# A change to a kernel

A Trainium2 kernel in raw Bass. Each change is traced through the code before it is run; then its result is given, and at the end why.

## The inputs

From the reference program:

~~~python
D_MODEL = 1024
BATCH = 1
SEQ = 512
DEPTH = 1
MEM_LEN = 256
MIX_WIDTH = D_MODEL
GDN_HEADS = 4
GDN_HEAD_DIM = 128
GDN_WIDTH = GDN_HEADS * GDN_HEAD_DIM
CFM_WIDTH = MIX_WIDTH - GDN_WIDTH
GDN_SHORT_CONV = 4
CHUNK = 64
CFM_KERNEL = 31
XATTN_HEADS = 4
XATTN_HEAD_DIM = D_MODEL // XATTN_HEADS
D_FF = 2816
FFN_CONV = 3
EPS = 1e-6
IN_COLS = 4 * GDN_WIDTH + 2 * GDN_HEADS + 2 * CFM_WIDTH
DEPTH_2 = 2
N_A_LAYERS = DEPTH_2 // 2
N_B_LAYERS = DEPTH_2 - N_A_LAYERS
RET_HEADS = 4
RET_QK_DIM = 256
RET_V_DIM = 512
RET_WIDTH = RET_HEADS * RET_V_DIM
RET_QK_WIDTH = RET_HEADS * RET_QK_DIM
RET_CHUNK = 128
ROPE_BASE = 10000.0
SB_HEADS = 8
SB_QK_DIM = 128
SB_V_DIM = 256
SB_QK_WIDTH = SB_HEADS * SB_QK_DIM
SB_WIDTH = SB_HEADS * SB_V_DIM
SB_BLOCK = 128
_drawn_inputs = setup_inputs
def setup_inputs(seed=0):
    out = dict(first_inputs(seed))
    for name, value in second_inputs(seed + 1).items():
        if name != "x":
            out[name + "_2"] = value
    return out
def setup_inputs(seed=0):
    import zlib
    import numpy as np
    out = dict(_drawn_inputs(seed))
    spreads = {}
    factors = {'cfm_ln_b': 3.114,
     'ffn_conv_b': 2.749,
     'ret_norm_post_2': 5.823,
     'kv_norm_2': 6.609,
     'sb_norm_pre_2': 6.175,
     'sb_norm_post_2': 6.991}
    for name, (base, spread) in spreads.items():
        noise = np.random.default_rng([zlib.crc32(name.encode()), seed]).standard_normal(out[name].shape)
        drawn = base * np.exp(spread * noise) if base else spread * noise
        out[name] = __import__('jax').numpy.asarray(drawn.astype(out[name].dtype))
    for name, factor in factors.items():
        out[name] = (out[name] * factor).astype(out[name].dtype)
    return out
~~~

## The kernel

This version passes the check below. Parts that the changes do not touch are left out, as marked.

~~~python
from contextlib import ExitStack
import numpy as np
import concourse.bass as bass
from concourse import mybir
F32 = mybir.dt.float32
F32R = mybir.dt.float32r
ALU = mybir.AluOpType
ACT = mybir.ActivationFunctionType
AXX = mybir.AxisListType.X
T = 512
NB = 4
EPS = 1e-6
# ... lines 13 to 38 left out
    def wait_ge(self, sem, value):
        if self.had.get(sem.name, 0) < value:
            self.had[sem.name] = value
            self.e.wait_ge(sem, value)
class Dry:
    def __init__(self):
        self.n = 0
    def wait_ge(self, *a, **k):
        return self
    def then_inc(self, *a, **k):
        return self
    matmul = transpose = activation = tensor_tensor = tensor_scalar = scalar_tensor_tensor = wait_ge
    tensor_copy = tensor_reduce = reciprocal = bn_stats = bn_aggr = memset = dma_start = wait_ge
# ... lines 52 to 54 left out
        self.both = first, last
# ... lines 56 to 111 left out
def program(nc, A, out):
    root = ExitStack()
    with root:
# ... lines 115 to 133 left out
        RC = alloc(root, "rc", [128, 16])
# ... lines 135 to 148 left out
        with ExitStack() as ph:
# ... lines 150 to 162 left out
            SMV = alloc(ph, "smv", [128, 160])
# ... lines 164 to 225 left out
        ab = SMV[:, 0:32].rearrange("p (b c) -> p b c", c=8)
        def sv(i, n=16):
            return SMV[:, 32 + i * 16:32 + i * 16 + n]
        def sv3(i):
            return sv(i).rearrange("p (b h) -> p b h", h=4)
# ... lines 231 to 260 left out
        def by_head(i, p):
            return sv3(i)[:, :, 2 * p:2 * p + 2].rearrange("p b h -> p h b")
# ... lines 263 to 278 left out
        wabh, wabl, lgt, lgp, dcv, dca = (
            sig(n) for n in ("wab_hi", "wab_lo", "logit_sbuf", "logit_ps", "decay_vec", "decay_act"))
        vtp, vts = sig("v_tok_ps"), sig("v_tok")
        gmm, gdv, gac, ggp = (sig(n) for n in ("gdn_ps", "gdn_vec", "gdn_act", "gdn_pool"))
# ... lines 283 to 293 left out
        signals = [d_prm, d_prs, xsum, d_cst, d_wab, d_mem, d_cm, d_ch, d_cs, d_dd, d_sb, *d_x, *d_h, *d_w, hi, lo, used, xh, xl,
                   x2h, x2l, sq, sa, cs, ms, pw, dg, rw, rb, hs, zero, hvp, yr, cv, cva, wabh, wabl, lgt, lgp, dcv, dca, vtp, vts,
                   gmm, gdv, gac, ggp, memh, meml, memq, mems, glv, gla, tpd, tpa, tpp, kmv, vma, gtv, gta, lnv, lna, lnp,
# ... lines 297 to 347 left out
        def tensor_program(e):
# ... lines 349 to 363 left out
            def beat():
                bg.tick()
                fg.tick()
                side.tick()
# ... lines 368 to 477 left out
            t.then_inc(*lgp("ab"))
# ... lines 479 to 482 left out
            def logits():
# ... lines 484 to 488 left out
                rel[7] = [(dcv, "ab")]
                yield
            def decay():
                yield
                pe.wait_ge(*dcv["g"])
# ... lines 494 to 496 left out
                one(b[:, 16:32], BLK, sv(1), False, True).then_inc(*gmm("cum"))
                rel[6] = [(dcv, "cum")]
                yield
                b = bank(6)
                pe.wait_ge(*dcv["cum"])
                e.transpose(b[0:16, 0:128], sv(3), IDN[:]).then_inc(*gmm("g16"))
                rel[6] = [(dcv, "g16")]
                yield
                for p in range(2):
                    for h in range(2):
                        b = bank(6 + h)
                        pe.wait_ge(*dcv["g16"])
# ... lines 509 to 512 left out
                        t.then_inc(*gmm(("grow", p, h)))
                        rel[6 + h] = [(dcv, ("diff", p, h)), (dca, ("ea", p, h))]
                    yield
                yield
            def chain(p):
# ... lines 518 to 526 left out
                t.then_inc(*gmm((p, "kk")))
# ... lines 528 to 544 left out
                t.then_inc(*gmm((p, "qk")))
# ... lines 546 to 552 left out
                t.then_inc(*gmm((p, "tl")))
                rel[A_] = [(gac, (p, "tl", 0))]
                yield
                for n_ in range(5):
# ... lines 557 to 563 left out
                    t.then_inc(*gmm((p, "lt", n_)))
# ... lines 565 to 573 left out
                    t.then_inc(*gmm((p, "tt", n_)))
                    rel[B_] = [(gdv, (p, "tt", n_ + 1))]
                    if n_ < 4:
# ... lines 577 to 581 left out
                        t.then_inc(*gmm((p, "tx", n_)))
                        rel[A_] = [(gac, (p, "tl", n_ + 1))]
                    yield
                for h in range(2):
# ... lines 586 to 589 left out
                    t.then_inc(*gmm((p, "keys", h)))
                    rel[KBANK[p][h]] = [(gdv, (p, "keys", h))]
                yield
                for h in range(2):
# ... lines 594 to 602 left out
                    t.then_inc(*gmm((p, "u", h)))
                    rel[KBANK[p][h]] = [(gac, (p, "u", h))]
                yield
                for par in range(2):
# ... lines 607 to 614 left out
                    t.then_inc(*gmm((p, "w", par)))
# ... lines 616 to 619 left out
                for n in range(8):
# ... lines 621 to 627 left out
                    t.then_inc(*gmm((p, "ws", n)))
# ... lines 629 to 634 left out
                    if n < 7:
# ... lines 636 to 639 left out
                        t.then_inc(*gmm((p, "kv", n)))
# ... lines 641 to 645 left out
                    t.then_inc(*gmm((p, "o", n)))
# ... lines 647 to 1052 left out
        def scalar_program(e):
# ... lines 1054 to 1056 left out
            def beat(n=1):
                for _ in range(n):
                    bg.tick()
                    fg.tick()
                    side.tick()
                    gp.tick()
            def ahead(n):
                while st["hi"] < min(n, NS):
                    j = st["hi"]
                    ac.wait_ge(*d_w[j % NRAW][j])
                    if j >= NSPL:
                        ac.wait_ge(*used[j - NSPL])
                    e.activation(SH[j % NSPL][:], RAW[j % NRAW][:], ACT.Copy).then_inc(*hi(j))
                    st["hi"] += 1
            def square(key, dst, src, *after):
                for w in after:
                    ac.wait_ge(*w)
                e.activation(dst, src, ACT.Square).then_inc(*sq(key))
            def y_square(b, k, src, *after):
                if k == 0 and b > 1:
                    ac.wait_ge(*rw[("h", b - 1)])
                if k == 3:
                    ac.wait_ge(*sa[("y", b, 1)])
                square(("y", b, k), SQ[(k - 1) % 2][:] if k else SA[:], src, *after)
            def y_half_square(b, k, hf, src, *after):
                if hf:
                    ac.wait_ge(*(sa[("y", b, k)] if k < 7 and b < 5 else cs[("y", b, 0)]))
                else:
                    ac.wait_ge(*sa[("y", b, 3 if k < 6 else 2)])
                square(("y", b, k, hf), half(SQ, k % 4), src, *after)
            def y_rstd(b, hf):
                ac.wait_ge(*zero["eps"])
                ac.wait_ge(*cs[("y", b, hf)])
                if b > 1:
                    ac.wait_ge(*yv[("y", b - 1, "n", 7, 1)])
                e.activation(YR[:, TH[hf]], PS[7][:, TH[hf]], ACT.Ln, scale=1.0 / 1024, bias=EPB[:]).then_inc(
                    *yr((b, hf, "ln")))
                ac.wait_ge(*yr[(b, hf, "ln")])
                e.activation(YR[:, TH[hf]], YR[:, TH[hf]], ACT.Exp, scale=-0.5).then_inc(*yr((b, hf)))
            def h_square(b, k, hf):
                if hf:
                    ac.wait_ge(*(sa if k in H_PAIR[b] else cs)[("h", b, k, 0)])
                ac.wait_ge(*hv[(b, k, hf)])
                square(("h", b, k, hf), hsq(k), H[:, k, TH[hf]])
            def tile_hi(b, k, hf, g, dst, s, key, free):
                ac.wait_ge(*hv[(b, k, hf)])
                ac.wait_ge(*free)
                e.activation(dst[:, k, TH[hf]], H[:, k, TH[hf]], ACT.Copy, scale=prm(g[0], g[1] + k)).then_inc(
                    *s((key, k, hf)))
            ac.wait_ge(*d_prm["prm"])
            e.preload_act_table_set("natural_log_exp_and_others")
            for k in range(8):
                ac.wait_ge(*d_x[k][k])
                e.activation(XH[:, k, :], xt(k), ACT.Copy, scale=prm("norm_g", k)).then_inc(*xh(("x", k)))
                for n in {0: (1,), 1: (2,), 3: (3,), 7: (4,)}.get(k, ()):
                    ahead(n)
                square(("x", k), xsq(k), xt(k))
            ac.wait_ge(*d_wab["wab"])
            e.activation(WABH[:], WAB, ACT.Copy).then_inc(*wabh(0))
            ac.wait_ge(*zero["eps"])
            ac.wait_ge(*cs["x"])
            e.activation(RB[:], PS[7][:], ACT.Ln, scale=1.0 / 1024, bias=EPB[:]).then_inc(*yr(("x", "ln")))
            ac.wait_ge(*yr[("x", "ln")])
            e.activation(RB[:], RB[:], ACT.Exp, scale=-0.5).then_inc(*yr("x"))
            ac.wait_ge(*d_prs["prs"])
            def conv_act(n):
                p, i = n // 6, n % 6
                tile = (i // 2) * 4 + 2 * p + i % 2
                dst = QKS[p][:, i, :] if i < 4 else hd(R2[p], i - 4)
                ac.wait_ge(*cv[(n, 3)])
                if p == 0:
                    ac.wait_ge(*xl[("x", 7)])
                e.activation(dst, CA[n % 2][:], ACT.Silu).then_inc(*cva(tile))
            def decay():
                yield
                ac.wait_ge(*dcv["cum"])
                e.activation(sv(5), sv(3), ACT.Exp).then_inc(*dca("eg"))
                ac.wait_ge(*dcv["rest"])
                e.activation(sv(7), sv(7), ACT.Exp).then_inc(*dca("ekd"))
                yield
# ... lines 1137 to 1143 stand in the diff
                    yield
                relu_exp(1)
                yield
            def relu_exp(p):
                ac.wait_ge(*dcv[("diff", p, 1)])
                e.activation(UA[p], UA[p], ACT.Relu, scale=-1.0).then_inc(*dca(("relu", p)))
                ac.wait_ge(*dca[("relu", p)])
                e.activation(UA[p], UA[p], ACT.Exp, scale=-1.0).then_inc(*dca(("dec", p)))
            def chain(p):
                QK = QKS[p]
                yield
                for h in range(2):
                    ac.wait_ge(*cva[2 * p + h])
                    e.activation(Q2[p][:, h, :], QK[:, h, :], ACT.Square, scale=QSCALE).then_inc(*gac((p, "sq", h)))
                yield
                for _ in range(4):
                    yield
                ac.wait_ge(*gmm[(p, "tl")])
                e.activation(UT[p], PS[KBANK[p][0]][:], ACT.Copy).then_inc(*gac((p, "tl", 0)))
                yield
                for n_ in range(5):
                    yield
                    if n_ < 4:
                        ac.wait_ge(*gmm[(p, "tx", n_)])
                        e.activation(UT[p], PS[KBANK[p][0]][:], ACT.Copy).then_inc(*gac((p, "tl", n_ + 1)))
                    yield
                yield
                for h in range(2):
                    ac.wait_ge(*gmm[(p, "u", h)])
                    e.activation(hd(R3[p], h), PS[KBANK[p][h]][:], ACT.Copy).then_inc(*gac((p, "u", h)))
                yield
                for par in range(2):
                    ac.wait_ge(*gmm[(p, "w", par)])
                    dst = R1[p].rearrange("p (g q c) -> p g q c", q=2, c=64)[:, :, par, :]
                    e.activation(dst, g3(PS[KBANK[p][par]][:]), ACT.Copy).then_inc(*gac((p, "w", par)))
                yield
                for _ in range(16):
                    yield
                for h in range(2):
                    ac.wait_ge(*gmm[(p, "o", 7)])
                    e.activation(QK[:, h, :], PS[6 + h][:], ACT.Copy).then_inc(*gac((p, "ot", h)))
            def mem():
                for k in range(8):
                    ac.wait_ge(*d_mem["mem"])
                    e.activation(MXH[:, k, :], mt(k), ACT.Copy, scale=prm("mem_g", k)).then_inc(*memh(("m", k)))
                    if k > 2:
                        ac.wait_ge(*mems[k - 2])
                    e.activation(MSQR[k % 2] if k else MSUM[:], mt(k), ACT.Square).then_inc(*memq(k))
                    yield
                for _ in range(3):
                    yield
            tmps = [KQ[:, 2, :], KQ[:, 3, :]]
            def taps_gp(c):
                for j in range(31):
                    w = prm("cw", c * 31 + j)
                    src = CP[:, c, 2 + j:2 + j + T]
                    ac.wait_ge(*glv[(c, "glu")])
                    if j == 0:
                        e.activation(ACC[:, c, :], src, ACT.Identity, scale=w, bias=prm("cb", c)).then_inc(*tpa((c, 0)))
                    else:
                        if j >= 3:
                            ac.wait_ge(*tpp[(c, j - 2)])
                        elif c == ON_GP[1]:
                            ac.wait_ge(*tpp[(ON_GP[0], 28 + j)])
                        if "switch" in gpb:
                            ac.wait_ge(*cva[11])
                        gpb[("tmp", c, j)], gpb["last"] = tmps[j % 2], (c, j)
                        e.activation(tmps[j % 2], src, ACT.Copy, scale=w).then_inc(*tpa((c, j)))
                    yield
            gpb.pop("switch", 0)
            ahead(7)
# ... lines 1215 to 1229 stand in the diff
            beat(3)
            ahead(10)
            bg.add(chain(0))
            def glu(c, j):
                beat(3)
                ahead(j + 5)
                if c == 0:
                    conv_act(4)
                    conv_act(5)
                ac.wait_ge(*glv[(c, "sg")])
                e.activation(VF[:], VF[:], ACT.Sigmoid).then_inc(*gla(c))
                beat(3)
                ahead(j + 6)
                if c in ON_GP:
                    gp.add(taps_gp(c))
            glu(0, 6)
            side.add(mem())
            glu(1, 8)
            for n in range(6, 12):
                beat(3)
                ahead(9 + n)
                conv_act(n)
                if n == 10:
                    fg.add(chain(1))
            gpb["switch"] = gpb["last"]
            tmps[:] = [CA[0][:], CA[1][:]]
            glu(2, 16)
            glu(3, 18)
            def cfm_norm():
                for _ in range(5):
                    yield
                for c in range(4):
                    ac.wait_ge(*lnv[("xc", c)])
                    if c < 2:
                        ac.wait_ge(*onp[(1, c)])
                    e.activation(CSQ[c][:], ACC[:, c, :], ACT.Square).then_inc(*lnq(c))
                for _ in range(4):
                    yield
                ac.wait_ge(*lnp["var"])
                e.activation(CRS, PS[5][:], ACT.Ln, scale=1.0 / 512, bias=EPB[:]).then_inc(*lna("ln"))
                ac.wait_ge(*lna["ln"])
                e.activation(CRS, CRS, ACT.Exp, scale=-0.5).then_inc(*lna("rs"))
                yield
            def cfm_tail(c):
                ac.wait_ge(*lnv[("sc", c)])
                e.activation(ACC[:, c, :], ACC[:, c, :], ACT.Silu, bias=prm("lb", c)).then_inc(*lna(c))
                ac.wait_ge(*lna[c])
                ac.wait_ge(*used[39])
                e.activation(X2H[:, 4 + c, :], ACC[:, c, :], ACT.Copy).then_inc(*x2h(("2mix", 4 + c)))
            def gdn_out(p):
                for h in range(2):
                    ac.wait_ge(*gac[(p, "ot", h)])
                    if p:
                        ac.wait_ge(*onp[(0, h)])
                    e.activation(SQ[h][:], QKS[p][:, h, :], ACT.Square).then_inc(*onq((p, "o", h)))
                for _ in range(3):
                    yield
                for h in range(2):
                    ac.wait_ge(*onp[(p, h)])
                    ac.wait_ge(*(onv[(0, "nrm", h)] if p else rw["mem"]))
                    e.activation(RS[h], PS[ONB[p][h]][:], ACT.Ln, scale=1.0 / 128, bias=EPQ[:]).then_inc(
                        *onq((p, "ln", h)))
                for h in range(2):
                    ac.wait_ge(*onq[(p, "ln", h)])
                    e.activation(RS[h], RS[h], ACT.Exp, scale=-0.5).then_inc(*onq((p, "rs", h)))
                for _ in range(2):
                    yield
            def head_hi(k):
                ac.wait_ge(*onv[(k // 2, "fin", k % 2)])
                e.activation(X2H[:, k, :], GT[:, k, :], ACT.Copy).then_inc(*x2h(("2mix", k)))
            def mem_v(cg, j):
                for tb in range(2):
                    ac.wait_ge(*used[j + 3 if tb else (j + 3, 0)])
                    ac.wait_ge(*onv[(0, "fin", 1)])
                    ac.wait_ge(*pw["mem"])
                    e.activation(VM[:, tb, cg * 512:cg * 512 + 512], PS[2 * cg + tb][:],
                                 ACT.Copy, scale=LNC[:, 2 + tb:3 + tb]).then_inc(*vma((cg, tb)))
            bg.drain()
            side.drain()
            for i, (kind, n) in enumerate(KEYS_GATES):
# ... lines 1310 to 1344 left out
            def y_first(y, b, m, j, bk, src_used=None):
                ac.wait_ge(*used[j])
                if b:
                    y_square(b, m, PS[bk][:])
                e.activation(Y[:, m, :], PS[bk][:], ACT.Copy).then_inc(*ya((y, m)))
# ... lines 1350 to 1392 left out
            def attend(h):
# ... lines 1394 to 1396 left out
                for u in range(2):
# ... lines 1398 to 1400 left out
                    for v in range(2):
                        tb = 2 * u + v
                        e.activation(Pm[:, tb, :], PS[4 + u][:, v * 256:v * 256 + 256], ACT.Exp, scale=1.0 / 16,
# ... lines 1404 to 1501 left out
            for h in range(4):
# ... lines 1503 to 1515 left out
                for tb in range(NB):
# ... lines 1517 to 1519 left out
                    e.activation(VH[:, tb, :], PS[RVB[h][tb]][:], ACT.Copy, scale=RC[:, tb:tb + 1]).then_inc(*rta(("v", h, tb)))
# ... lines 1521 to 1527 left out
                for tb in range(NB):
# ... lines 1529 to 1531 left out
                    e.activation(GR[:, tb, :], PS[tb][:], ACT.Silu, scale=RC[:, tb:tb + 1]).then_inc(*rta(("g", h, tb)))
# ... lines 1533 to 1553 left out
            def weights(p, h):
# ... lines 1555 to 1579 left out
                e.activation(F, F, ACT.Exp, scale=-1.0).then_inc(*sta(("exp", p, h)))
# ... lines 1581 to 1588 left out
                for s in range(NB):
                    n, o = (4 - s) * 128, SOFF[s]
                    ac.wait_ge(*stv[("c", p, h, s)])
                    e.activation(ZHS[h][:, o:o + n], ZZ[:, o:o + n], ACT.Exp)
                    e.activation(ZZ[:, o:o + n], ZZ[:, o:o + n], ACT.Exp).then_inc(*sta(("w", p, h, s)))
# ... lines 1594 to 1622 left out
            for p in range(4):
# ... lines 1624 to 1632 left out
                        beat(2)
                        ahead(j + i + 5)
                    while flow["z"] < 2 * p:
                        bg.tick()
                bg.drain()
                for part in (weights, values):
                    for h in range(2):
                        bg.add(part(p, h))
                j += 4
                if p:
                    flow["hold"] = True
                    sout(p - 1)
                    flow["hold"] = False
                    j += 4
                for part in ("gv" if p == 3 else "vg"):
                    for i in range(4):
                        if part == "g" or i < 3:
                            beat(2)
                            ahead(j + i + 5)
                        if part == "g":
                            ac.wait_ge(*stv[("g", p, i)])
                            e.activation(GS[:, i, :], GS[:, i, :], ACT.Silu).then_inc(*sta(("g", p, i)))
                            flow["g"].add((p, i))
                    if part == "v":
                        for tb in range(NB):
                            ac.wait_ge(*used[j + 3 if tb == 3 else (j + 3, tb)])
                            if p:
                                ac.wait_ge(*stm[("o", p - 1, 1, 1)])
                            e.activation(VH[:, tb, :], PS[SVB[p][tb]][:], ACT.Copy,
                                         scale=RC[:, tb:tb + 1]).then_inc(*sta(("v", p, tb)))
                            if tb % 2:
                                beat()
                        ahead(j + (8 if p == 3 else 9))
                        flow["v"].add(p)
                    j += 4
            while len(bg.todo) > 1:
                bg.tick()
            sout(3)
            boundary(5, j, 0, [], 2)
        def vector_program(e):
            ve = Lane(e)
            bg, fg, side, tp = Side(), Side(), Side(), Side()
            st = {"lo": 0}
            def beat(n=1, taps=1):
                for _ in range(n):
                    bg.tick()
                    fg.tick()
                    side.tick()
                    tp.ticks(taps)
            def low(n):
                while st["lo"] < min(n, NS):
                    j = st["lo"]
                    ve.wait_ge(*hi[j])
                    e.tensor_tensor(SL[j % NSPL][:], RAW[j % NRAW][:], SH[j % NSPL][:].bitcast(F32),
                                    ALU.subtract).then_inc(*lo(j))
                    st["lo"] += 1
            def diag(dst, n, col):
                return e.tensor_tensor(dst.rearrange("p (a b) -> p a b", b=128), bm(IDN[:], n), bc(col, 128), ALU.mult)
            def mean_sq(key, n=NB):
                ve.wait_ge(*cs[(*key, h_heads(key[1])[-1], 1)])
                e.tensor_scalar(MSQ[:, 0:n], PS[4][:, 0:n], 1.0 / 1024, EPS, ALU.mult, ALU.add).then_inc(*ms(key))
            def rstd_diag(key):
                ve.wait_ge(*pw[key])
                diag(DG[:], NB, RC[:, 0:NB]).then_inc(*dg(key))
            def row_copy(key):
                ve.wait_ge(*rw[key])
                e.tensor_copy(RB[:], PS[HRB[key[1]]][:]).then_inc(*rb(key))
            ve.wait_ge(*d_prm["prm"])
            for k in range(8):
                ve.wait_ge(*xh[("x", k)])
                e.scalar_tensor_tensor(XL[:, k, :], xt(k), prm("norm_g", k), XH[:, k, :].bitcast(F32), ALU.mult,
                                       ALU.subtract).then_inc(*xl(("x", k)))
                if k:
                    ve.wait_ge(*sq[("x", k)])
                    if k > 1:
                        ve.wait_ge(*xsum[k - 1])
                    e.tensor_tensor(xsq(0), xsq(0), xsq(k), ALU.add).then_inc(*xsum(k))
                for n in {0: (1,), 1: (2,), 3: (3,), 7: (4,)}.get(k, ()):
                    low(n)
            ve.wait_ge(*wabh[0])
# ... lines 1713 to 1719 stand in the diff
                ve.wait_ge(*used[j])
                ve.wait_ge(*yr["x"])
                ve.wait_ge(*(cv[(n - 1, 3)] if n else zero["pad"]))
                e.tensor_tensor(PAD[:, 4:4 + T], PS[bk][:], RB[:], ALU.mult).then_inc(*cv((n, 0)))
                ve.wait_ge(*cv[(n, 0)])
                if n >= 2:
                    q, i2 = (n - 2) // 6, (n - 2) % 6
                    ve.wait_ge(*cva[(i2 // 2) * 4 + 2 * q + i2 % 2])
# ... lines 1728 to 1733 stand in the diff
            def decay():
                yield
                ve.wait_ge(*gmm["cum"])
                e.tensor_copy(SMV[:, 80:112], PS[6][:, 0:32]).then_inc(*dcv("cum"))
                ve.wait_ge(*dcv["cum"])
                e.tensor_tensor(sv(7), sv(4), sv(3), ALU.subtract).then_inc(*dcv("rest"))
                yield
                ve.wait_ge(*gmm["g16"])
                e.tensor_copy(G16, PS[6][0:16, 0:128]).then_inc(*dcv("g16"))
                yield
# ... lines 1744 to 1749 stand in the diff
                            t = e.tensor_tensor(g3(UA[p][R, h * 256:h * 256 + 256]),
                                                b[R, :].rearrange("p (b q c) -> p b q c", q=2, c=64)[:, :, par, :],
                                                bc(sv3(3)[:, :, 2 * p + h][R], 64), ALU.subtract)
                            if par:
                                t.then_inc(*dcv(("diff", p, h)))
                    yield
                yield
            def chain(p):
                QK = QKS[p]
                A_, B_ = (PS[i] for i in KBANK[p])
                yield
                ve.wait_ge(*gmm[(p, "kk")])
                ve.wait_ge(*d_ch["ch"])
                KD = hd(R3[p], 0)
                e.tensor_tensor(g3(KD), g3(B_[:]), bm(csh["id64"], 8), ALU.mult).then_inc(*gdv((p, "kd")))
                ve.wait_ge(*gdv[(p, "kd")])
                e.tensor_reduce(smp(p, MSQK), g3(KD), AXX, ALU.add).then_inc(*gdv((p, "kn")))
                ve.wait_ge(*gdv[(p, "kn")])
                e.tensor_scalar(smp(p, MSQK), smp(p, MSQK), 1.0, EPS, ALU.mult, ALU.add).then_inc(*gdv((p, "msk")))
                yield
                yield
                ve.wait_ge(*ggp[(p, "rk")])
# ... lines 1772 to 1778 stand in the diff
                e.tensor_tensor(hb(smp(p, FK)), hb(smp(p, FJ)), by_head(7, p), ALU.mult).then_inc(*gdv((p, "fk")))
                yield
                for h in range(2):
                    ve.wait_ge(*vtp[(p, h)])
                    ve.wait_ge(*gdv[(p, "nk")])
                    e.tensor_tensor(h3(R1[p], h), A_[:].rearrange("p (b c) -> p b c", c=128),
                                    bc(smp(p, NK)[:, 4 * h:4 * h + 4], 128), ALU.mult).then_inc(*vts((p, h)))
                    if h == 0:
                        yield
                ve.wait_ge(*gmm[(p, "kk")])
                ve.wait_ge(*ggp[(p, "ul")])
                e.tensor_tensor(UL[p], UL[p], B_[:], ALU.mult).then_inc(*gdv((p, "lt")))
                ve.wait_ge(*d_ch["ch"])
                ve.wait_ge(*gdv[(p, "lt")])
                e.scalar_tensor_tensor(g3(UTT[p]), g3(UL[p]), -1.0, bm(csh["m1t"], 8), ALU.mult, ALU.mult).then_inc(
                    *gdv((p, "tta")))
                ve.wait_ge(*gdv[(p, "tta")])
                e.tensor_tensor(g3(UTT[p]), g3(UTT[p]), bm(csh["id64"], 8), ALU.add).then_inc(*gdv((p, "tt", 0)))
                yield
                ve.wait_ge(*gmm[(p, "qk")])
                e.tensor_tensor(UA[p], UA[p], B_[:], ALU.mult).then_inc(*gdv((p, "at")))
                yield
                for n_ in range(5):
                    ve.wait_ge(*gmm[(p, "lt", n_)])
                    e.scalar_tensor_tensor(g3(UX[p]), g3(A_[:]), -1.0, bm(csh["id64"], 8), ALU.mult, ALU.add).then_inc(
                        *gdv((p, "xx", n_)))
                    if n_ < 2:
                        h = n_
                        ve.wait_ge(*dca[("ea", p, h)])
                        e.tensor_tensor(QK[:, h, :], QK[:, h, :], hd(R4[p], h), ALU.mult).then_inc(*gdv((p, "qe", h)))
                        e.tensor_copy(EG[p][:, h, :], hd(R4[p], h)[:, 63:T:64]).then_inc(*gdv((p, "eg", h)))
                    yield
                    ve.wait_ge(*gmm[(p, "tx" if n_ < 4 else "tt", n_)])
                    e.tensor_copy(UTT[p], B_[:]).then_inc(*gdv((p, "tt", n_ + 1)))
                    yield
                for h in range(2):
                    ve.wait_ge(*gmm[(p, "keys", h)])
                    ve.wait_ge(*gdv[(p, "fk")])
                    ve.wait_ge(*gdv[(p, "eg", 1)])
                    ve.wait_ge(*dca["eg"])
                    b3 = (A_, B_)[h][:].rearrange("p (b c) -> p b c", c=128)
                    e.tensor_tensor(h3(R2[p], h), b3, bc(sv3(5)[:, :, 2 * p + h], 128), ALU.mult)
                    e.tensor_tensor(h3(R4[p], h), b3, bc(smp(p, FK)[:, 4 * h:4 * h + 4], 128), ALU.mult).then_inc(
                        *gdv((p, "keys", h)))
                yield
                yield
                yield
                VN = QK[:, 2:4, :].rearrange("p h (b c) -> p h b c", c=128)
                U4 = v4(R3[p])
                for n in range(8):
                    tb, R = n // 2, RR[n % 2]
                    ve.wait_ge(*gac[(p, "u", 1)])
                    ve.wait_ge(*gmm[(p, "ws", n)])
                    e.tensor_tensor(VN[R, :, tb, :], U4[R, :, tb, :],
                                    A_[R, 0:256].rearrange("p (h c) -> p h c", h=2), ALU.subtract).then_inc(
                        *gdv((p, "vn", n)))
                    yield
                    if n < 7:
                        ve.wait_ge(*gmm[(p, "kv", n)])
                        ve.wait_ge(*(gdv[(p, "s", n - 1)] if n else ggp[(p, "s0")]))
                        for h in range(2):
                            t = e.scalar_tensor_tensor(SS[:, h, :], SS[:, h, :], EG[p][:, h, n:n + 1],
                                                       B_[:, h * 128:h * 128 + 128], ALU.mult, ALU.add)
                            if h:
                                t.then_inc(*gdv((p, "s", n)))
                    yield
            def mem():
                for k in range(8):
                    ve.wait_ge(*memh[("m", k)])
                    e.scalar_tensor_tensor(MXL[:, k, :], mt(k), prm("mem_g", k), MXH[:, k, :].bitcast(F32), ALU.mult,
                                           ALU.subtract).then_inc(*meml(("m", k)))
                    yield
                yield
                ve.wait_ge(*cs["m"])
                e.tensor_scalar(LNC[:, 0:2], PS[3][:, 0:2], 1.0 / 1024, EPS, ALU.mult, ALU.add).then_inc(*ms("mem"))
                yield
                ve.wait_ge(*pw["mem"])
                diag(DG[:, 0:256], 2, LNC[:, 2:4]).then_inc(*dg("mem"))
                yield
                ve.wait_ge(*rw["mem"])
                ve.wait_ge(*dcv["cum"])
                e.tensor_copy(MRB, PS[3][:, 0:256]).then_inc(*rb("mem"))
                yield
            def taps(c):
                for q in range(31):
                    w = prm("cw", c * 31 + q)
                    src = CP[:, c, 2 + q:2 + q + T]
                    if q == 0:
                        ve.wait_ge(*glv[(c, "glu")])
                        ve.wait_ge(*zero["cp"])
                        ve.wait_ge(*xl[("x", 7)])
                        e.tensor_scalar(ACC[:, c, :], src, w, prm("cb", c), ALU.mult, ALU.add).then_inc(*tpd((c, q)))
                    else:
                        ve.wait_ge(*tpd[(c, q - 1)])
                        e.scalar_tensor_tensor(ACC[:, c, :], src, w, ACC[:, c, :], ALU.mult, ALU.add).then_inc(
                            *tpd((c, q)))
                    yield
            conv(0, 0, 0)
            low(5)
            conv(1, 1, 1)
            ve.wait_ge(*lgp["ab"])
            e.tensor_tensor(ABT, PS[4][0:8, :], RB[0:8, :], ALU.mult).then_inc(*lgt(0))
            low(6)
            conv(2, 2, 2)
            low(7)
            ve.wait_ge(*lgp["tok"])
            e.tensor_copy(SMV[:, 0:32], PS[7][:, 0:32]).then_inc(*dcv("ab"))
            ve.wait_ge(*dcv["ab"])
            av = ab[:, :, 0:4]
            e.tensor_tensor(av, av, bm(PRM[:, PCOL["dtb"]:PCOL["dtb"] + 4], 4), ALU.add).then_inc(*dcv("ab1"))
            conv(3, 3, 3)
            ve.wait_ge(*dca["ln"])
            ve.wait_ge(*dcv["ab1"])
            e.scalar_tensor_tensor(sv3(1), av, 0.0, sv3(0), ALU.max, ALU.add).then_inc(*dcv("soft"))
# ... lines 1893 to 1903 stand in the diff
            def glu(c, j):
                beat(3)
                ve.wait_ge(*used[j])
                ve.wait_ge(*lgp["tok"])
                if c:
                    ve.wait_ge(*glv[(c - 1, "glu")])
                e.tensor_tensor(VF[:], PS[GLB[c][0]][:], RB[:], ALU.mult).then_inc(*glv((c, "sg")))
                low(j + 4)
                beat(3)
                cp = CP[:, c, 32:32 + T]
                ve.wait_ge(*used[j + 1])
                if c == 3:
                    ve.wait_ge(*mems[7])
                e.tensor_tensor(cp, PS[GLB[c][1]][:], RB[:], ALU.mult).then_inc(*glv((c, "cp")))
                ve.wait_ge(*glv[(c, "cp")])
                ve.wait_ge(*gla[c])
                e.tensor_tensor(cp, cp, VF[:], ALU.mult).then_inc(*glv((c, "glu")))
                low(j + 5)
                if c not in ON_GP:
                    tp.add(taps(c))
            glu(0, 6)
            side.add(mem())
            glu(1, 8)
            for n in range(6, 12):
                beat(3)
                conv(n, 4 + n, n % 2)
                low(8 + n)
                if n == 10:
                    fg.add(chain(1))
            glu(2, 16)
            glu(3, 18)
            def cfm_norm():
                yield
                ve.wait_ge(*tpp[(0, 30)])
                ve.wait_ge(*tpd[(1, 30)])
                ve.wait_ge(*tpd[(3, 30)])
                e.tensor_tensor(CT, ACC[:, 0, :], ACC[:, 1, :], ALU.add).then_inc(*lnv(("acc", 1)))
                ve.wait_ge(*lnv[("acc", 1)])
                e.tensor_tensor(CT, CT, ACC[:, 3, :], ALU.add).then_inc(*lnv(("acc", 3)))
                yield
                ve.wait_ge(*tpp[(2, 30)])
                ve.wait_ge(*lnv[("acc", 3)])
                e.tensor_tensor(CT, CT, ACC[:, 2, :], ALU.add).then_inc(*lnv("acc"))
                yield
                yield
                for c in range(4):
                    ve.wait_ge(*lnp["mean"])
                    e.scalar_tensor_tensor(ACC[:, c, :], PS[4][:], -1.0 / 512, ACC[:, c, :], ALU.mult,
                                           ALU.add).then_inc(*lnv(("xc", c)))
                yield
                yield
                ve.wait_ge(*lnq[0])
                for c in range(1, 4):
                    ve.wait_ge(*lnq[c])
                    if c > 1:
                        ve.wait_ge(*lnv[("sq", c - 1)])
                    e.tensor_tensor(CSQ[0][:], CSQ[0][:], CSQ[c][:], ALU.add).then_inc(*lnv(("sq", c)))
                for _ in range(5):
                    yield
                for c in range(4):
                    ve.wait_ge(*lna["rs"])
                    e.scalar_tensor_tensor(ACC[:, c, :], ACC[:, c, :], prm("lg", c), CRS, ALU.mult, ALU.mult).then_inc(
                        *lnv(("sc", c)))
                yield
            def gdn_out(p):
                QK = QKS[p]
                yield
                for h in range(2):
                    ve.wait_ge(*gac[(p, "sq", h)])
                    ve.wait_ge(*onq[(p, "o", h)])
                    e.tensor_tensor(SQ[h][:], SQ[h][:], Q2[p][:, h, :], ALU.add).then_inc(*onv((p, "sq", h)))
                for _ in range(4):
                    yield
                for h in range(2):
                    ve.wait_ge(*onq[(p, "rs", h)])
                    e.scalar_tensor_tensor(QK[:, h, :], QK[:, h, :], prm("gn"), RS[h], ALU.mult, ALU.mult).then_inc(
                        *onv((p, "nrm", h)))
                yield
            def head_out(k):
                ve.wait_ge(*onv[(k // 2, "nrm", k % 2)])
# ... lines 1984 to 1992 left out
            for i, (kind, n) in enumerate(KEYS_GATES):
                if i == 9:
                    side.add(gdn_out(0))
                if kind == "mk":
# ... lines 1997 to 1999 left out
                    if n == 0:
                        ve.wait_ge(*gmm[(0, "w", 1)])
# ... lines 2002 to 2103 left out
            def attend(h):
# ... lines 2105 to 2118 left out
                e.reciprocal(SX[:, 12:16], SX[:, 8:12]).then_inc(*axv(("r", h)))
# ... lines 2120 to 2188 left out
            def y_add(key, m, j, bk, before):
                ve.wait_ge(*used[j])
                ve.wait_ge(*before)
                e.tensor_tensor(Y[:, m, :], Y[:, m, :], PS[bk][:], ALU.add).then_inc(*yv(key))
# ... lines 2193 to 2499 left out
        def pool_program(e):
            po = Lane(e)
            bg, fg, side, gp = Side(), Side(), Side(), Side()
            def beat(n=1):
                for _ in range(n):
                    bg.tick()
                    fg.tick()
                    side.tick()
                    gp.tick()
# ... lines 2509 to 2537 left out
            def decay():
                for _ in range(4):
                    yield
                for p in range(2):
                    po.wait_ge(*dca[("dec", p)])
# ... lines 2543 to 2545 left out
            def chain(p):
# ... lines 2547 to 2559 left out
                for n_, s in enumerate(LEVELS):
                    po.wait_ge(*(gmm[(p, "lt", n_ - 2)] if n_ >= 2 else gdv[(p, "lt")]))
# ... lines 2562 to 2570 left out
                if p:
                    po.wait_ge(*gdv[(0, "s", 6)])
                    po.wait_ge(*gmm[(0, "o", 7)])
# ... lines 2574 to 2720 left out
def constants():
# ... lines 2722 to 2738 left out
    for h in range(4):
        lg = np.log1p(-np.exp2(-5.0 - h))
        diff = np.arange(T)[None, :] - p
        rd.append(np.where(diff >= 0, np.exp(lg * np.maximum(diff, 0)), 0.0) / 16.0)
# ... lines 2743 to 2757 left out
    I = {k: np.asarray(v) for k, v in inputs.items()}
# ... lines 2759 to 2801 left out
~~~

## The check

Each version is built for the chip and then run in the instruction-level simulator with its race detector on. The run must end, and the outputs must be finite and agree with the reference within bounds. A version can fail by a data race, a semaphore race, a deadlock, NaN or inf, wrong values, a read of memory that it has not written, or a refusal by the build. The simulator fills memory that was never written with NaN and refuses most reads of bytes that still belong to an earlier tile. The race detector takes semaphore waits and drains, with what follows from them, as order. Queue order serves between TensorE's matmuls and transposes, except in the row-tile case below; on another engine it does not order a compute instruction's write after an earlier compute instruction's read, whatever the distance. It also counts as data races, when nothing orders them, two engines on one PSUM bank and 32-partition quadrant, reads included; two matmuls from different row tiles of one tiling mode into one bank and quadrant; and two Pool instructions in which different Q7 cores both read or both write the same 16 partitions, the cores being counted from each operand's start partition. A wait on an engine's compute instruction covers its earlier compute instructions. Most reads of SBUF or PSUM bytes last written under another tensor's name are refused, padding included.

## Change 1, to the kernel above

~~~diff
--- before.py
+++ after.py
@@ -1137,7 +1137,7 @@
                 yield
                 for p in range(2):
                     for h in range(2):
-                        ac.wait_ge(*dcv[("diff", p, h)])
+                        ac.wait_ge(*gmm[("grow", p, h)])
                         e.activation(hd(R4[p], h), PS[6 + h][:], ACT.Exp).then_inc(*dca(("ea", p, h)))
                     if p:
                         relu_exp(0)
@@ -1215,15 +1215,15 @@
             ahead(8)
             for n in range(3):
                 conv_act(n)
-            ac.wait_ge(*dcv["ab1"])
-            e.activation(sv3(2), ab[:, :, 4:8], ACT.Sigmoid).then_inc(*dca("beta"))
             e.preload_act_table_set("natural_log_exp_and_others")
             e.activation(LNC[:, 12:16], PRM[:, PCOL["alog"]:PCOL["alog"] + 4], ACT.Exp).then_inc(*dca("ea"))
+            ac.wait_ge(*dcv["ab1"])
             e.activation(sv3(0), ab[:, :, 0:4], ACT.Abs).then_inc(*dca("abs"))
             ac.wait_ge(*dca["abs"])
             e.activation(sv(0), sv(0), ACT.Exp, scale=-1.0).then_inc(*dca("exp"))
             ac.wait_ge(*dca["exp"])
             e.activation(sv(0), sv(0), ACT.Ln, bias=1.0).then_inc(*dca("ln"))
+            e.activation(sv3(2), ab[:, :, 4:8], ACT.Exp, scale=-1.0).then_inc(*dca("beta"))
             conv_act(3)
             ahead(9)
             side.add(decay())
@@ -1713,7 +1713,7 @@
             e.tensor_tensor(WABL[:], WAB, WABH[:].bitcast(F32), ALU.subtract).then_inc(*wabl(0))
             ve.wait_ge(*d_cst["one"])
             ve.wait_ge(*d_prs["prs"])
-            def conv(n, j, bk):
+            def conv(n, j, bk, mid=0):
                 p, i = n // 6, n % 6
                 tile = (i // 2) * 4 + 2 * p + i % 2
                 C = CA[n % 2]
@@ -1728,6 +1728,8 @@
                 e.tensor_scalar(C[:], PAD[:, 1:1 + T], prm("gconv", tile * 4), None, ALU.mult).then_inc(
                     *cv((n, "t", 0)))
                 for q in (1, 2, 3):
+                    if q == 2:
+                        beat(mid)
                     ve.wait_ge(*cv[(n, "t", q - 1)])
                     e.scalar_tensor_tensor(C[:], PAD[:, 1 + q:1 + q + T], prm("gconv", tile * 4 + q), C[:], ALU.mult,
                                            ALU.add).then_inc(*cv((n, "t", q) if q < 3 else (n, 3)))
@@ -1744,6 +1746,7 @@
                 for p in range(2):
                     for h in range(2):
                         ve.wait_ge(*gmm[("grow", p, h)])
+                        ve.wait_ge(*dca[("ea", p, h)])
                         b = PS[6 + h]
                         for par in range(2):
                             R = RR[par]
@@ -1772,7 +1775,7 @@
                 e.tensor_tensor(smp(p, NK), smp(p, RQK), smp(p, MSQK), ALU.mult).then_inc(*gdv((p, "nk")))
                 e.tensor_tensor(smp(p, FJ), smp(p, RQK), smp(p, RQK), ALU.mult).then_inc(*gdv((p, "rk2")))
                 ve.wait_ge(*gdv[(p, "rk2")])
-                ve.wait_ge(*dca["beta"])
+                ve.wait_ge(*dcv["beta"])
                 e.tensor_tensor(hb(smp(p, FJ)), hb(smp(p, FJ)), by_head(2, p), ALU.mult).then_inc(*gdv((p, "fj")))
                 ve.wait_ge(*gdv[(p, "fj")])
                 ve.wait_ge(*dca["ekd"])
@@ -1893,11 +1896,14 @@
             ve.wait_ge(*dcv["soft"])
             ve.wait_ge(*dca["ea"])
             e.scalar_tensor_tensor(sv3(1), sv3(1), -1.0, bm(LNC[:, 12:16], 4), ALU.mult, ALU.mult).then_inc(*dcv("g"))
+            ve.wait_ge(*dca["beta"])
+            e.tensor_scalar(sv3(2), sv3(2), 1.0, 1.0, ALU.mult, ALU.add).then_inc(*dcv("beta1"))
+            ve.wait_ge(*dcv["beta1"])
+            e.reciprocal(sv3(2), sv3(2)).then_inc(*dcv("beta"))
             low(8)
             side.add(decay())
             beat(2)
-            conv(4, 4, 5)
-            beat()
+            conv(4, 4, 5, mid=1)
             conv(5, 5, 0)
             low(9)
             bg.add(chain(0))
~~~

### Trace

1. The hunks in order.
   - Scalar `decay`: the `Exp` of `PS[6 + h]` into `hd(R4[p], h)` waits `gmm[("grow", p, h)]` instead of `dcv[("diff", p, h)]`.
   - Scalar main line: the Sigmoid is removed and the `ab1` wait moves below `dca("ea")`. `dca("beta")` now comes from `Exp(-b)` into `sv3(2)`, after `dca("ln")`.
   - Vector `conv`: gains `mid` and calls `beat(mid)` before q = 2.
   - Vector `decay`: waits `dca[("ea", p, h)]` before reading banks 6 and 7.
   - Vector `chain`: waits `dcv["beta"]` instead of `dca["beta"]`.
   - Vector main line: adds `beta1` and `beta` on `sv3(2)`, and moves the third beat into `conv(4, 4, 5, mid=1)`.

2. Does PSUM stay free of conflicts on banks 6 and 7? For p=0, h=0 TensorE writes bank 6 and increments `gmm(("grow",0,0))`. Scalar waits for it, reads bank 6 and increments `dca(("ea",0,0))`. Vector waits for grow and then ea, and reads bank 6 for both `par` values. While Vector is in bank 6, Scalar may read bank 7 for h=1, which is another bank. TensorE's next use sees `rel[6 + h] = [(dcv, ("diff", p, h)), (dca, ("ea", p, h))]`. Both readers are listed, so the reversed order does not expose the rewrite for p=1. The Trainium skill's PSUM page states that even two reads by different engines on one bank and quadrant collide; here the new ea wait separates them.

3. Is there a conflict with the `G16` copy from `PS[6][0:16, 0:128]`? TensorE issues grow only after `pe.wait_ge(*dcv["g16"])`, so that Vector read has finished. The bank 7 read `PS[7][:, 0:32]` is `dcv("ab")`, earlier on Vector and covered by the same wait.

4. What did the dropped diff wait cover for the write to `R4[p]`? It covered Vector's work up to diff. Now grow covers Vector's work up to `g16`, through TensorE. Between `g16` and diff(0,0), Vector does the end of conv(4), conv(5), `low(9)` and a first chain tick that only yields. Those touch `PAD`, `CA`, `PS[0]` and the weight ring. Before diff(1,1) the second chain tick touches `R3[0]` and the small statistics. None names `R4`. Later readers wait: `qe` waits `dca[("ea", p, h)]`, and the write of `h3(R4[p], h)` follows on the same queue after that wait. The allocation of `R4` is left out, so an alias cannot be checked there.

5. `relu_exp(p)` reads and rewrites `UA[p]`. It keeps its own `ac.wait_ge(*dcv[("diff", p, 1)])`, and diff(p,1) also covers diff(p,0). The write by Vector is therefore still ordered before Relu.

6. Can the mutual waits close a cycle? Scalar ticks of `decay`: tick 1 is empty, tick 2 does eg and ekd, tick 3 is empty, tick 4 does ea(0,0) and ea(0,1), tick 5 does ea(1,0), ea(1,1) and relu_exp(0), tick 6 does relu_exp(1). `beat(3)` gives ticks 1 to 3, and the first `beat(3)` of `glu(0, 6)` gives 4 to 6. Vector: `beat(2)` gives ticks 1 and 2 (cum, rest), `mid` gives 3 (g16), and `glu(0, 6)` gives 4 (diff p=0) and 5 (diff p=1). The ea of each p precedes the first Scalar wait on a diff of that p. Even relu_exp(0) in tick 5 needs only diff(0,1), which needs ea(0,1) from tick 4.

7. Vector diff(0,0) now depends on Scalar getting past `ahead(10)`, which needs hi(9), hence `d_w` for 9 and `used[9 - NSPL]`. Could TensorE be stuck at grow(1), waiting for diff(0), before that `used` arrives? Four splits are asked for by `k` = 7 of the x loop, so `NSPL` is likely at least 4 and the index at most 5. Vector's `conv(5, 5, 0)` already waits `used[5]` before any diff, in the passing version too. So TensorE finishes 5 without needing diff(0). The raw slot of 9 needs an earlier split, at most 8, and `low(9)` precedes Vector's glu. No cycle arises.

8. Does the `g16` wait inside conv(4) need anything issued after it? At q=2, Vector has issued `cv((4, 0))`, which comes after the read of bank 5, and taps 0 and 1. The transpose needs `dcv["cum"]`, from tick 2. Only `conv_act(4)` needs `cv[(4, 3)]` from outside Vector, and Scalar reaches it after `glu`'s first beat. `conv(5)` waits the activation of conv 3, and `conv_act(3)` precedes Scalar's `beat(3)`. The moved beat holds nothing back.

9. Does the moved beat disturb data? At that point bg, fg and tp are empty, and side holds only `decay`. `G16` is written while `PAD` and `CA[0]` are live. It was formerly written between conv(4) and conv(5), while `CA[0]` still awaited `conv_act(4)` and with `PAD` about to be rewritten. It can therefore share neither. The next tap keeps its wait on `cv[(n, "t", q - 1)]`. Other calls use `mid=0`, and `range(0)` does nothing.

10. The beta arithmetic: `sv3(2)` is `SMV[:, 64:80]` as [128,4,4]. Scalar writes exp(-b); Vector adds 1 and takes the reciprocal, giving 1/(1+exp(-b)), the sigmoid. The RAW hazards close in order: `dca["beta"]`, then `dcv["beta1"]`, then `dcv["beta"]` in `chain`. The Exp reads `ab[:, :, 4:8]` after the `ab1` wait now before Abs; ab1 follows `dcv("ab")`, and Vector's in-place add touched only columns 0:4. The cum copy writes 80:112, beside 64:80 and not in it.

11. Does the moved `ab1` wait leave `dca("ea")` bare? It reads `PRM`, covered by `ac.wait_ge(*d_prs["prs"])`, and writes `LNC[:, 12:16]`. Vector reads that after `dca["ea"]`. The other printed `LNC` uses near here are columns 0:4. The tuple keys `("ea", p, h)` differ from `"ea"`.

12. Counts and tables: `dca` is incremented only by Scalar and `dcv` only by Vector in the printed lines, in issue order, and keys resolve to their new places. Vector's "beta" wait is the fifth event of that Scalar group, with no Vector wait between ln and it. The skill's ScalarE page puts exp and ln in one set, with table loads placed by the compiler back end. Reciprocal runs on Vector, as that page advises. Every operand is fp32 in SBUF.

13. Do other readers of `sv3(2)` rely on `dca["beta"]`? The printed one is `by_head(2, p)` in Vector's `chain`, which is updated. Pool's chain lines are left out; no printed line shows Pool reading it.

14. Weighing: no fault is found. The riskiest new access is Scalar's early read of `PS[6 + h]`, closed by Vector's `ve.wait_ge(*dca[("ea", p, h)])` and TensorE's two-entry `rel[6 + h]`. What remains is an unseen alias of `R4` or an unseen reader of beta. The forecast is that the version passes.

Verdict before the run: it passes the check (chance of passing: 88 in 100).

### Result

The version passed the check.

## Why change 1 passed

A near version failed with a data race:

~~~text
PsumBankConflict: PSUM bank conflict (core 0): DVE READ(ps6) and the earlier Activation READ(ps6) both use PSUM bank 6, partitions 0-31, and nothing orders them: the earlier instruction is Activation instruction #41 and engine DVE is only synchronized with Activation instructions through #37.
Prior Instruction I-10125 : ACT Activation wait:S[gdn_ps]>=3 out=[dt.float32@u_x3_set:[[1024, 128], [1, 512]]] in=[dt.float32@ps6_set:[[512, 128], [1, 512]], 0, 1, 0] func=ActivationFunctionType.Exp  update:S[decay_act]++1
[cut]
~~~

From that version to this one:

~~~diff
--- before.py
+++ after.py
@@ -1747,4 +1747,5 @@
                     for h in range(2):
                         ve.wait_ge(*gmm[("grow", p, h)])
+                        ve.wait_ge(*dca[("ea", p, h)])
                         b = PS[6 + h]
                         for par in range(2):
~~~

Banks 6 and 7 are the place most easily broken. `PS[6 + h]` has two readers after each `grow`: Scalar's `Exp` into `hd(R4[p], h)` and Vector's subtraction. In the passing kernel, Scalar's wait on `dcv[("diff", p, h)]` put Vector's read first. Here Scalar waits `gmm[("grow", p, h)]`, which by itself would release both readers from one TensorE result. `ve.wait_ge(*dca[("ea", p, h)])` restores an order, now Scalar first.

The near version lacks only that line. Its message names DVE and Activation, both READ, on bank 6, partitions 0-31. The Activation waits `S[gdn_ps]>=3`, and by printed order `cum`, `g16` and `("grow", 0, 0)` are increments 1, 2 and 3, so it is the `Exp` for p=0, h=0. Vector was synchronized only through Activation #37, while the read is #41. The DVE access is likely the `diff` subtraction for the same p and h.

The deciding rule, that two engines on one bank and quadrant conflict even when both read, comes from the message, and the skill's PSUM page measures the same on trn2. TensorE's rewrite stays guarded because `rel[6 + h]` lists both `diff` and `ea`. Neither version was run on a chip.

The trace in hindsight. The forecast was right. Step 2 decided it: it ran p=0, h=0 by hand, named the read-against-read rule and closed it with the `ea` wait and the two entries of `rel[6 + h]`. Step 6 showed that the reversed wait makes no cycle. Step 4 left open whether `R4` aliases another buffer, since its allocation is left out, and step 13 left open a possible Pool reader of `sv3(2)` in left-out lines. Step 7 rested partly on a bound for `NSPL`, whose value is not printed. The pass settles these three for the simulator's check only.

To carry over. When a change frees one engine's PSUM read from waiting on another engine's read of the same bank and quadrant, check that a wait in the other direction separates the two reads, and that the next TensorE write still waits for both.
